# A change to a kernel

A Trainium2 kernel in raw Bass. Each change is traced through the code before it is run; then its result is given, and at the end why.

## The inputs

From the reference program:

~~~python
D_MODEL = 1024
BATCH = 1
SEQ = 256
DEPTH = 2
BLOCK = 128
A_WIDTH = D_MODEL // 2
A_HEAD_DIM = 64
A_HEADS = A_WIDTH // A_HEAD_DIM
A_KV_HEADS = A_HEADS // 4
WINDOW = 128
B_WIDTH = D_MODEL - A_WIDTH
SSM_GROUP = 16
SSM_GROUPS = B_WIDTH // SSM_GROUP
SSM_STATE = 64
DT_MIN = 0.001
DT_MAX = 0.1
C_WIDTH = D_MODEL
C_HEADS = A_HEADS
C_HEAD_DIM = C_WIDTH // C_HEADS
C_KV_HEADS = C_HEADS // 4
IDX_HEADS = 8
IDX_DIM = 64
TOPK_MAX = 256
NUM_BUCKETS = 32
REL_MAX_DIST = 1024
EPS = 1e-6
NEG_INF = -1e30
EVEN_SPLITS = (A_WIDTH, A_KV_HEADS * A_HEAD_DIM, A_KV_HEADS * A_HEAD_DIM, A_WIDTH, B_WIDTH, B_WIDTH)
ODD_SPLITS = (C_WIDTH, C_KV_HEADS * C_HEAD_DIM, C_KV_HEADS * C_HEAD_DIM, C_WIDTH,
              IDX_HEADS * IDX_DIM, IDX_DIM, IDX_HEADS)
N_EVEN = (DEPTH + 1) // 2
N_ODD = DEPTH // 2
GRID_W = 64
CTX_LEN = 256
N_MIXERS = 2
N_ATTN_LAYERS = (DEPTH + 1) // 2
N_SSM_LAYERS = DEPTH // 2
HEAD_DIM = 64
N_HEADS = D_MODEL // HEAD_DIM
N_KV_HEADS = N_HEADS // 4
def setup_inputs(seed=0):
    out = dict(first_inputs(seed))
    for name, value in second_inputs(seed + 1).items():
        if name != "x":
            out[name + "_2"] = value
    return out
def setup_inputs(seed=0):
    import zlib
    import numpy as np
    out = dict(_drawn_inputs(seed))
    spreads = {}
    factors = {'norm_g': 2.772,
     'ev_q_norm_g': 8.0,
     'ev_k_norm_g': 8.0,
     'ev_sinks': 4.818,
     'ev_ssm_log_dt': 3.976,
     'ev_ssm_a_re': 200.0,
     'ev_ssm_a_im': 4.087,
     'ev_ssm_b_re': 5.222,
     'ev_ssm_b_im': 5.128,
     'ev_ssm_c_re': 5.246,
     'ev_ssm_c_im': 5.494,
     'ev_glu_b': 8.0,
     'od_q_norm_g': 8.0,
     'od_k_norm_g': 8.0,
     'ada_b_2': 3.453,
     'norm_mix_g_2': 2.819,
     'norm_ffn_g_2': 2.704,
     'attn_sinks_2': 64.0,
     'ssm_conv_b_2': 64.0,
     'ssm_D_2': 120.782,
     'ssm_norm_g_2': 23.52}
    for name, (base, spread) in spreads.items():
        noise = np.random.default_rng([zlib.crc32(name.encode()), seed]).standard_normal(out[name].shape)
        drawn = base * np.exp(spread * noise) if base else spread * noise
        out[name] = __import__('jax').numpy.asarray(drawn.astype(out[name].dtype))
    for name, factor in factors.items():
        out[name] = (out[name] * factor).astype(out[name].dtype)
    return out
~~~

## The kernel

This version passes the check below. Parts that the changes do not touch are left out, as marked.

~~~python
import math
from contextlib import ExitStack
import numpy as np
import concourse.bass as bass
from concourse import mybir
F32 = mybir.dt.float32
BF16 = mybir.dt.bfloat16
F32R = mybir.dt.float32r
ACT = mybir.ActivationFunctionType
ALU = mybir.AluOpType
AX_X = mybir.AxisListType.X
P = 128
D = 1024
KT = D // P
L = 256
# ... lines 16 to 26 left out
FT = FF // P
FH = FT // 2
DI = 2048
DT_ = DI // P
GROUPS = 8
M_HEADS = 32
RING = 4
# ... lines 34 to 38 left out
PI2_B = round((TWO_PI - PI2_A) * 2 ** 20) / 2 ** 20
# ... lines 40 to 54 stand in the diff
    ("od_in", 24), ("qkv", 12), ("w_o", 8),
    ("ffn0a_in", 2 * FH), ("ffn0a_out", KT), ("ffn0b_in", 2 * FH), ("ffn0b_out", KT), ("ssm_dt", 1), ("ssm_in", 48),
    ("ffn1a_in", 2 * FH), ("ffn1a_out", KT), ("ffn1b_in", 2 * FH), ("ffn1b_out", KT),
]
LIN_TILES = [
# ... lines 60 to 73 left out
def bases(table):
    at, out = 0, {}
    for name, n in table:
        out[name] = at
        at += n
    return out
# ... lines 80 to 93 left out
    def link(self, ins):
        self.mark(ins)
        self.settle()
class Memory:
    def __init__(self, tensor, at=0):
        self.tensor, self.at = tensor, at
# ... lines 100 to 124 left out
def twice(ap):
    return ap.unsqueeze(1).to_broadcast([ap.shape[0], 2, ap.shape[1]])
def each(ap, n):
    return ap.unsqueeze(2).to_broadcast([ap.shape[0], ap.shape[1], n])
def program(nc, t):
    with ExitStack() as ctx:
        def sb(name, shape, dt=F32):
            return ctx.enter_context(nc.sbuf_tensor(name, shape, dt))
        sems = {}
        def sig(name):
# ... lines 135 to 141 stand in the diff
        ring = sb("ring", [P, RING, SLOT])
# ... lines 143 to 148 left out
        mod = sb("mod", [P, 2, 48, 2])
        modb = sb("modb", [P, 2, 48])
# ... lines 151 to 156 left out
        def places(*tensors):
            with ExitStack() as shared:
                return [shared.enter_context(nc.sbuf_tensor(n, s, dt)) for n, s, dt in tensors]
        arena, hn = places(("arena", [P, ARENA], F32), ("hn", [P, KT, 2 * L], F32))
        W_UNITS = 4
        hid_split, w_split, hn_hi, _, hn_lo = places(
# ... lines 163 to 165 left out
        _, od_hi, w_split_od = places(
            ("od_start", [P, 20480], F32), ("od_hi", [P, KT, L], F32R), ("w_split_od", [P, W_UNITS, 2, KT * P], F32R))
        od_lo = hn_lo[:, :, L:2 * L]
        _, rows_split, ident_split = places(
            ("rows_start", [P, 27648], F32), ("rows_split", [P, 2, L], F32R), ("ident_split", [P, 2 * M_HEADS], F32R))
        _, w_split_ssm = places(("ssm_start", [P, 18432], F32), ("w_split_ssm", [P, 2, 2, KT * P], F32R))
        whole_arena = sb("whole_arena", [P, ARENA + HN])
        lin = ctx.enter_context(nc.psum_tensor("lin", [P, RING, 2 * L], F32))
        aux = ctx.enter_context(nc.psum_tensor("aux", [P, AUX, 2 * L], F32))
        modp = ctx.enter_context(nc.psum_tensor("modp", [P, 2 * L], F32))
# ... lines 176 to 186 left out
        at = sq0_at = mem.at
        sq0 = mem.take(5, L)
        sq_end = mem.at
        mem.at = at
# ... lines 191 to 194 left out
        mem.at = max(end, sq_end)
# ... lines 196 to 206 left out
        mem.at = sq0_at + 5 * L
        c_tmp = [mem.take(SSM_TILES, STEPS, 16)]
        mem.at = sq0_at + 3 * EV_HEADS * P
# ... lines 210 to 253 left out
        at = mem.at
        sq1 = mem.take(10, L)
        end = mem.at
        mem.at = at
        pt1 = mem.take(OD_HEADS, 3 * P)
        mem.at = max(end, mem.at)
# ... lines 260 to 273 left out
        mem.at = 22528 + HN
# ... lines 275 to 280 left out
        at = mem.at
        xc = mem.take(DT_, L)
        mem.at = at
        state = mem.take(GROUPS, 2, L)
        bm = mem.take(GROUPS, 2 * L)
        cm = mem.take(GROUPS, L)
        x_tok = mem.take(QT, DI)
        at = mem.at
        xc_tok = mem.take(QT, DI)
        end = mem.at
        mem.at = at
        decay = [mem.take(2, 3 * L)]
        from_start = [mem.take(2, 2, L)]
        decay.append(mem.take(2, 3 * L))
        mem.at = end
# ... lines 296 to 319 left out
        def lin_count(tile):
            return tile + 1
        def full(eng, banks, tile, later=0):
            eng.wait_ge(sig(banks + "_full"), later + (lin_count(tile) if banks == "lin" else tile + 1))
# ... lines 324 to 326 left out
        def taken(eng, banks, tile, turns=0):
            sems_, n = (lin_free, RING) if banks == "lin" else (aux_free, AUX)
            eng.wait_ge(sems_[tile % n], turns + (tile // n + 1))
# ... lines 330 to 335 left out
        def cb_tile(g):
# ... lines 337 to 355 stand in the diff
        def by_power(ap, n):
# ... lines 357 to 361 left out
        def turn_u(act, own, quarters):
# ... lines 363 to 369 left out
            act.sem_inc(sig("u_turned"), 1)
        block = ctx.enter_context(nc.Block())
        @block.sync
# ... lines 373 to 380 stand in the diff
                        b, i = b + i * RING, 0
                    if b >= RING or not isinstance(i, int):
                        which, value = used[b - RING] if isinstance(i, int) else used[b]
# ... lines 384 to 390 stand in the diff
                    if b == RING + 1 and name == "ev_in":
                        sp.dma_start(kmat, t["kd"]).then_inc(sig("kd_in"), 16)
                    if b == RING + 2 and name == "ev_in":
                        for dst, const in ((pair[:], "pair"), (qk_g[:], "qk_g"), (sink[:], "sink"), (sc_c[:], "cc"),
                                           (glu_b[:], "glu_b"), (group_pick[:], "group_pick"), (modb[:], "modb"),
# ... lines 396 to 419 left out
        def chain(name):
            if name[:3] == "ssm":
                return "ssm_dt", w_split_ssm, 2, 0
            if name[:4] == "ffn1":
                return "ffn1a_in", w_split, W_UNITS, 0
            if name == "od_in":
# ... lines 426 to 435 stand in the diff
        def weights_hi(act, name, u):
            parts, w, b = unit(name, u)
            act.wait_ge(w_in[b % RING], 16 * (b // RING + 1))
            before = lin_of[name] + u - chain(name)[2]
            if before >= lin_of[chain(name)[0]]:
                full(act, "lin", before)
            act.activation(parts[:, 0], w, ACT.Copy).then_inc(sig("w_high"), 1)
        def weights_lo(dve, name, u):
            parts, w, _ = unit(name, u)
            dve.wait_ge(sig("w_high"), unit_of[name] + u + 1)
            dve.tensor_tensor(parts[:, 1], w, parts[:, 0].bitcast(F32), ALU.subtract).then_inc(sig("w_low"), 1)
        @block.gpsimd
        def _(pool):
# ... lines 449 to 476 left out
            taken(pool, "lin", lin_of["ffn0b_out"] + KT - 1)
            for dst, name in ((conv_w, "conv_w"), (tri, "tri")):
                pool.dma_start(dst, t[name]).then_inc(sig("ssm_in"), 16)
            def gate_y(n):
# ... lines 481 to 490 stand in the diff
                gate_y(n)
# ... lines 492 to 494 left out
        def ada_copies(act, first, n):
            for m in range(first, first + n):
                act.wait_ge(sig("ada_used"), 4 * m + 4)
# ... lines 498 to 504 stand in the diff
                if before is not None:
                    before(kt)
                if after is not None:
                    taken(act, "lin", lin_of[after] + kt)
                act.activation(hn[:, kt, 0:width], xres[:, kt, 0:width], ACT.Square).then_inc(sig("squares"), 1)
            if meanwhile is not None:
                meanwhile()
            tile = aux_of[f"norm{k}"]
            full(act, "aux", tile)
# ... lines 514 to 519 stand in the diff
                    act.wait_ge(sig("scaled"), KT * nth + kt + 1)
                    for s in range(width // L):
                        cols = hn[:, kt, s * L:(s + 1) * L]
                        by = mod[:, layer, chunk * KT + kt, s:s + 1]
                        if split:
                            act.activation(hn_hi[:, kt, s * L:(s + 1) * L], cols, ACT.Identity, bias=by)
                        ins = act.activation(cols, cols, ACT.Identity, bias=by)
                    ins.then_inc(sig("shifted" if split else "hn_ready"), 1)
# ... lines 528 to 540 left out
            full(act, "aux", tile)
            frees(act.activation(head_roots[:, 0:n], aux[:, tile % AUX, 0:n], ACT.Sqrt, scale=scale, bias=eps[:]),
                  "aux", tile)
# ... lines 544 to 549 left out
                full(dve, "aux", tile)
# ... lines 551 to 554 left out
                    frees(ins, "aux", tile)
# ... lines 556 to 558 left out
                full(act, "aux", tile)
                frees(act.activation(dst(m), src(aux[:, tile % AUX]), ACT.Copy), "aux", tile)
# ... lines 561 to 578 left out
        def second_block_scalar(act, own):
            full(act, "aux", aux_of["out1"] + 7)
# ... lines 581 to 587 stand in the diff
                if n + W_UNITS < 12:
                    weights_hi(act, "qkv", n + W_UNITS)
# ... lines 590 to 593 left out
            for i in range(AT_HEADS + 2):
# ... lines 595 to 603 left out
                            frees(ins, "aux", tile)
# ... lines 605 to 612 left out
                if 8 <= i < 11:
                    weights_hi(act, "w_o", i - 8)
            full(act, "lin", output_tile(7))
# ... lines 616 to 628 stand in the diff
            own.link(act.activation(dt_tmp, dt_tmp, ACT.Exp, scale=-1.0))
# ... lines 630 to 632 left out
                tile = lin_of["ssm_in"] + n
# ... lines 634 to 651 left out
                full(act, "aux", tile)
                frees(act.activation(state[:, g].rearrange("p a b -> p (a b)"), aux[:, tile % AUX, :], ACT.Copy),
                      "aux", tile)
# ... lines 655 to 658 left out
            for h in range(M_HEADS):
                between, since = decay[h // 2 % 3][:, h % 2], from_start[h // 2 % 3][:, h % 2]
# ... lines 661 to 664 left out
                for d, qt, lo_, hi_, at in (parts[0], parts[3]):
                    own.mark(act.activation(between[:, at:at + L], aux[:, tile % AUX, d * L:(d + 1) * L], ACT.Relu,
                                            bias=cols_g[:, 0, qt, d * 32 + h:d * 32 + h + 1]))
                own.settle()
# ... lines 669 to 674 stand in the diff
                square_y(n)
            roots(act, "y_norm", 2 * GROUPS, 1.0 / L)
# ... lines 677 to 683 stand in the diff
        def turned_copies(eng, name, n, dst, per_row, parity, copy):
            for q in range(parity, n, 2):
                tile = aux_of[name] + q
                full(eng, "aux", tile)
                out, src = dst[:, q // per_row, (q % per_row) * 2 * L:(q % per_row + 1) * 2 * L], aux[:, tile % AUX, :]
                frees(copy(out, src, ACT.Copy) if parity == 0 else copy(out, src), "aux", tile)
        def normed(dve, k, width, a, shifted=False, split=None):
            def low(kt):
                dve.wait_ge(sig("shifted"), KT * split + kt + 1)
# ... lines 693 to 695 left out
            taken(dve, "aux", tile)
            dve.reciprocal(rcol[:, 0:width // P], rcol[:, 0:width // P]).then_inc(sig("rms"), 1)
            full(dve, "aux", tile + 1)
            for kt in range(KT):
                for s in range(width // L):
                    cols = slice(s * L, (s + 1) * L)
# ... lines 702 to 710 left out
            frees(dve.tensor_copy(rcol[:, 0:1], rcol[:, 0:1]), "aux", tile + 1)
# ... lines 712 to 734 left out
                full(dve, "aux", tile)
# ... lines 736 to 743 left out
                    in1=add, op0=ALU.mult, op1=ALU.add), "aux", tile)
                if n in (1, 5):
                    for m in range(2 if n == 1 else 3):
                        taken(dve, "aux", tile - m)
                    maxima(dve, own, layer, n // 4, logits, stats, sinks)
        def gated_tile(dve, tile, n, layer, chunk, parts):
            full(dve, "lin", tile)
            for s in range(parts):
                cols = slice(s * L, (s + 1) * L)
# ... lines 753 to 761 left out
        def modulated(dve, own, k, width, layer, chunk, split=None):
# ... lines 763 to 784 left out
        def convolve(dve, own, n):
            tile = lin_of["ssm_in"] + n
# ... lines 787 to 796 left out
            own.link(dve.scalar_tensor_tensor(out=dst[:, :, 1:L], in0=src[:, :, 0:L - 1], scalar=w(0),
# ... lines 798 to 808 stand in the diff
                weights_lo(dve, "qkv", u)
# ... lines 810 to 819 left out
                full(dve, "aux", tile)
                frees(tt(rope_tmp, aux[:, tile % AUX].rearrange("p (a b) -> p a b", a=2), twice(rope_cs[:, 1, :]),
                         ALU.mult), "aux", tile)
                own.link(tt(part, part, twice(rope_cs[:, 0, :]), ALU.mult))
                taken(dve, "aux", tile)
                own.link(tt(part, part, rope_tmp, ALU.add))
            dve.sem_inc(sig("roped"), 1)
# ... lines 827 to 830 left out
                        full(dve, "aux", tile)
# ... lines 832 to 857 left out
            weights_lo(dve, "w_o", 3)
            for n in range(KT):
                weights_lo(dve, *(("w_o", n + W_UNITS) if n < W_UNITS else ("ffn0a_in", n - W_UNITS)))
                gated_tile(dve, lin_of["w_o"] + n, n, 0, 2, 2)
            for n in range(RING):
                taken(dve, "lin", lin_of["w_o"] + KT - 1 - n)
            modulated(dve, own, 3, 2 * L, 0, 3, 1)
# ... lines 865 to 870 stand in the diff
# ... lines 871 to 886 left out
            dve.wait_ge(sig("ssm_in"), 32)
# ... lines 888 to 931 left out
            for i in range(DT_ + 3):
# ... lines 933 to 935 left out
                    full(dve, "aux", tile)
# ... lines 937 to 945 left out
                    frees(tt(c[:, 2, P:L], products[:, 3 * P:4 * P], tri[:, 1], ALU.mult), "aux", tile)
                for h in range(2 * i, 2 * i + 2) if i < DT_ else ():
                    tile = bc_tile(h)
                    full(dve, "aux", tile)
# ... lines 950 to 955 left out
                for h in range(2 * i - 2, 2 * i) if 1 <= i <= DT_ else ():
                    taken(dve, "aux", cb_tile(h // 4))
                    dve.wait_ge(sig("decays"), h + 1)
                    for d, qt, lo_, hi_, at in parts:
                        m = decay[(i - 1) % 3][:, h % 2, at:at + hi_ - lo_]
# ... lines 961 to 966 stand in the diff
            inverses(dve, "y_norm", 2 * GROUPS)
            for n in range(DT_):
                tile = aux_of["over_y_norm"] + n // 4
                full(dve, "aux", tile)
                ins = stt(out=ys[:, n], in0=ys[:, n], scalar=ssm_cols[:, 1, n:n + 1],
# ... lines 972 to 981 stand in the diff
        def _(act):
# ... lines 983 to 1009 left out
                    tile = lin_of["ev_in"] + n
# ... lines 1011 to 1037 left out
            for h in range(2):
                tile = aux_of["s5_y"] + h
                full(act, "aux", tile)
# ... lines 1041 to 1046 left out
                late = u_parts[:, 2 * h:2 * h + 2, :, 2:4]
# ... lines 1048 to 1061 stand in the diff
                act.wait_ge(sig("hn_ready"), KT + kt + 1)
                act.activation(od_hi[:, kt, :], hn[:, kt, 0:L], ACT.Copy).then_inc(sig("od_high"), 1)
            for m in range(2, W_UNITS):
                weights_hi(act, "od_in", m)
            into = [ki] + [qi[:, n] for n in range(4)] + [k1[:, n] for n in range(2)] + \
                [v1[:, n] for n in range(2)] + [q1[:, n] for n in range(8)] + [gate1[:, n] for n in range(8)]
            for n, dst in enumerate(into):
                tile = lin_of["od_ki"] + n
# ... lines 1070 to 1078 left out
                if n >= 6 and n % 2 == 0 and (n - 6) // 2 < 6:
                    m = (n - 6) // 2
                    tile = aux_of["index"] + m
                    full(act, "aux", tile)
# ... lines 1083 to 1101 stand in the diff
            own = Count(dve, sig("dve_own"))
# ... lines 1103 to 1163 left out
            for n in range(2):
                rows, cols = group_rows(n)
# ... lines 1166 to 1174 left out
            dve.sem_inc(sig("b_ready"), 1)
# ... lines 1176 to 1189 left out
            dve.sem_inc(sig("c_ready"), 1)
# ... lines 1191 to 1232 left out
            for h in range(2):
# ... lines 1234 to 1245 left out
                dve.sem_inc(sig("s5_x"), 1)
# ... lines 1247 to 1251 left out
                full(dve, "aux", tile)
# ... lines 1253 to 1259 left out
                full(dve, "aux", tile)
                frees(tt(cat[:, n, :], aux[:, tile % AUX, 0:L], gate_a[:, n, :], ALU.mult), "aux", tile)
            for n in range(4):
                tile = lin_of["glu"] + 2 * n
# ... lines 1264 to 1278 left out
            full(dve, "aux", tile)
            frees(ts(wi, aux[:, tile % AUX, 0:16].rearrange("p (a b) -> p a b", a=2), OD_HEADS ** -0.5, None,
                     ALU.mult), "aux", tile)
            taken(dve, "aux", tile)
# ... lines 1283 to 1312 left out
            for n in range(8):
                tile = aux_of["out1"] + n
                full(dve, "aux", tile)
                frees(tt(q1[:, n, :], aux[:, tile % AUX, 0:L], gate1[:, n, :], ALU.mult), "aux", tile)
            add_to_x("od_out")
            second_block_vector(dve, own)
        @block.tensor
        def _(pe):
# ... lines 1321 to 1325 left out
                pe.wait_ge(sems_[tile % n], tile // n)
# ... lines 1327 to 1333 stand in the diff
                    pe.wait_ge(w_in[b % RING], (i + (b // RING + 1)) * 16)
                    for j in range(tiles):
                        tile = tile0 + k * tiles + j
                        bank = tile % RING
                        if not isinstance(i, int) or tile + i * RING * tiles >= RING:
                            pe.wait_ge(lin_free[bank], i * tiles + tile // RING)
                        for kt in range(kts):
                            at = (j * kts + kt) * m
                            if norm is not None and isinstance(i, int) and i == k == j == 0:
                                pe.wait_ge(sig("hn_ready"), KT * norm + kt + 1)
# ... lines 1344 to 1349 left out
            def split_unit(name, u, kts, x, width, m=P, waits=None):
                parts, _, _ = unit(name, u)
                tile = lin_of[name] + u
                begin("lin", tile)
                pe.wait_ge(sig("w_low"), unit_of[name] + u + 1)
                for kt in range(kts):
                    if waits is not None:
# ... lines 1357 to 1367 left out
            def ada_groups(n):
                pe.wait_ge(sig("ada_copied"), n + 1)
                for j in range(2):
                    at = L + 16 * n + 8 * j
                    ins = mm(modp[:, at:at + 8], ada_sb[:, j * P:(j + 1) * P], group_pick[:], start=True, stop=True)
# ... lines 1373 to 1384 stand in the diff
                        for q in range(4):
                            at = (4 * part + q) * L
                            ins = mm(modp[32 * q:32 * q + 32, 0:L], sc_c[:, kt, :], ring[:, b % RING, at:at + L],
                                     start=kt == 0, stop=kt == KT - 1)
                    ins.then_inc(sig("ada_used"), 1)
                ada_at[0] += blocks
            def head_sums(name, groups, parts, src, squares=None):
                tile = aux_of[name]
                begin("aux", tile)
# ... lines 1394 to 1408 left out
                        begin("aux", tile)
# ... lines 1410 to 1419 left out
            def norm(k, width, between=None):
                tile = aux_of[f"norm{k}"]
                begin("aux", tile)
                pe.wait_ge(sig("square_sums"), k + 1)
                for n in range(width // P):
                    ins = mm(aux[:, tile % AUX, n:n + 1], hn[:, 0, n * P:(n + 1) * P], ones[:, 0:1], start=True, stop=True)
                fills(ins, "aux")
                if between is not None:
                    between()
                begin("aux", tile + 1)
                pe.wait_ge(sig("rms"), k + 1)
                for n in range(width // P):
                    ins = mm(aux[:, (tile + 1) % AUX, n * P:(n + 1) * P], rcol[:, n:n + 1].to_broadcast([P, P]),
                             ident[:], start=True, stop=True)
                fills(ins, "aux")
# ... lines 1435 to 1439 left out
            def ev_in(first, end):
# ... lines 1441 to 1444 left out
                        tile = lin_of["ev_in"] + 2 * n + j
# ... lines 1446 to 1457 left out
                begin("aux", tile)
# ... lines 1459 to 1471 left out
                    begin("aux", tile)
# ... lines 1473 to 1480 left out
                begin("aux", tile)
# ... lines 1482 to 1496 left out
                begin("aux", tile)
# ... lines 1498 to 1508 left out
                begin("aux", tile)
# ... lines 1510 to 1522 left out
                    begin("aux", tile)
# ... lines 1524 to 1533 left out
                    begin("aux", tile)
# ... lines 1535 to 1547 left out
            for j in range(4):
                tile = aux_of["out0"] + j
                begin("aux", tile)
                for s in range(2):
                    h = j + 4 * s
                    taken(pe, "aux", aux_of["probs0"] + h)
                    rows = slice(64 * s, 64 * s + 64)
                    mm(aux[rows, tile % AUX, 0:L], v_tok[:, 0, rows], pt[:, h, 0:L], start=True, stop=False)
# ... lines 1556 to 1569 stand in the diff
                begin("aux", tile)
                taken(pe, "lin", lin_of["od_ki"])
# ... lines 1572 to 1575 left out
            def index(n):
                if not 2 <= n < 8:
                    return
                m = n - 2
                tile = aux_of["index"] + m
                begin("aux", tile)
                if m == 0:
                    taken(pe, "lin", lin_of["od_in"] + 3)
                qt, heads, width = index_heads(m)
                for q, h in enumerate(heads):
                    ins = mm(aux[:, tile % AUX, q * width:(q + 1) * width],
                             half(qi[:, h // 2, qt * P:(qt + 1) * P], h % 2), half(ki, h % 2)[:, 0:width],
                             start=True, stop=True)
                fills(ins, "aux")
            def between(n):
# ... lines 1591 to 1616 stand in the diff
                taken(pe, "aux", aux_of["probs1"] + h)
                cols = slice((h // 4) * P, (h // 4 + 1) * P)
                mm(aux[:, tile % AUX, 0:L], v_tok1[:, 0, cols], pt1[:, h, 0:L], start=True, stop=False)
                ins = mm(aux[:, tile % AUX, P:L], v_tok1[:, 1, cols], pt1[:, h, L:3 * P], start=False, stop=True)
                fills(ins, "aux")
            for n in range(AUX):
# ... lines 1623 to 1629 stand in the diff
                taken(pe, "lin", lin_of["qkv"] + 11 - n)
            for n in range(5):
                tile = aux_of["rope"] + n
                begin("aux", tile)
                part = (k2 if n == 0 else q2[:, 2 * n - 2:2 * n])[:, :, 0:L]
                fills(mm(aux[:, tile % AUX, :], rope_perm, part, start=True, stop=True), "aux")
            for n in range(2):
                tile = aux_of["v_tok2"] + n
                begin("aux", tile)
# ... lines 1639 to 1644 left out
            for i in range(AT_HEADS + 3):
# ... lines 1646 to 1650 left out
                        begin("aux", tile)
                        mm(aux[:, tile % AUX, :], q[:, qt * P:(qt + 1) * P], k, start=True, stop=False)
                        cut = slice((1 - qt) * P, (2 - qt) * P)
                        fills(mm(aux[:, tile % AUX, cut], ident_b, mask_b2[:, qt, :], start=False, stop=True), "aux")
                    tile = score_tile(i, 2)
                    begin("aux", tile)
# ... lines 1657 to 1660 left out
                if i >= 4 and i % 2 == 0:
# ... lines 1662 to 1667 left out
                    for tokens_, kts in ((slice(0, L), range(4)), (slice(L, 2 * L), range(4, 6))):
                        for kt in kts:
                            for s in range(2):
                                rows = slice(64 * s, 64 * s + 64)
                                cols = slice((n // 4) * P + 64 * s, (n // 4) * P + 64 * s + 64)
# ... lines 1673 to 1689 left out
            for n in range(8):
# ... lines 1691 to 1697 stand in the diff
                    split_linear(f"ffn{n}{'ab'[half_]}_out", FH, lambda kt: (hid_split[:, 0, kt, 0:width],
# ... lines 1699 to 1705 stand in the diff
                width = 2 * L if tile < 24 else L
                split_unit("ssm_in", tile, KT, lambda kt: (hn_hi[:, kt, 0:width], hn_lo[:, kt, 0:width]), width)
            pe.wait_ge(sig("dt_rows"), 1)
            tile = aux_of["ssm_rows"]
            begin("aux", tile)
# ... lines 1711 to 1719 left out
                    begin("aux", tile)
# ... lines 1721 to 1732 left out
                begin("aux", tile)
# ... lines 1734 to 1739 left out
            turn("x_tok", 8, 4, lambda n: ys[:, n, :])
# ... lines 1741 to 1746 stand in the diff
                        tile = cb_tile(g)
                        begin("aux", tile)
# ... lines 1749 to 1754 left out
                        begin("aux", tile)
# ... lines 1756 to 1761 left out
                if i >= 2:
# ... lines 1763 to 1766 left out
                    pe.wait_ge(sig("c_decayed"), 2 * n + 2)
# ... lines 1768 to 1791 left out
def layout(i):
# ... lines 1793 to 1797 left out
    o["ev_in"] = host_tiles(np.concatenate([u, k, v, q[:, pair_q], ga[:, pair_q], gb], axis=1), 2)
    w = i["ev_w_out"][0]
    o["ev_out"] = host_tiles(np.concatenate([w[:512][pair_q], w[512:]]), 2)
    w = i["ev_glu_w"][0]
    o["glu"] = host_tiles(np.concatenate([w[:, s * 512 + n * P:s * 512 + (n + 1) * P] for n in range(4) for s in range(2)],
                                         axis=1), 4)
    w = i["od_w_in"][0]
    q, k, v, g, qi, ki, wi = np.split(w, np.cumsum([1024, 256, 256, 1024, 512, 64]), axis=1)
    small = np.concatenate([ki, wi], axis=1).reshape(KT, P, SMALL)
    o["od_small"] = small.transpose(1, 0, 2).reshape(1, P, KT * SMALL)
    o["od_in"] = host_tiles(np.concatenate([qi, k, v, q, g], axis=1), 2)
# ... lines 1809 to 1816 stand in the diff
    o["cc"] = np.concatenate([cc, np.zeros((P, KT, 30), np.float32)], axis=2)
    o["group_pick"] = (np.arange(P)[:, None] == (32 * np.arange(4)[:, None] + np.arange(2)).reshape(1, 8)).astype(np.float32)
    twice_ = lambda g: np.concatenate([g, g])
    o["qk_g"] = np.stack([twice_(i["ev_q_norm_g"][0]), twice_(i["ev_k_norm_g"][0]), i["od_q_norm_g"][0],
# ... lines 1821 to 1838 left out
    o["qkv"] = host_tiles(np.concatenate([k, v, q[:, slots]], axis=1), 2)
    o["w_o"] = host_tiles(i["attn_w_o_2"][0][slots], 2)
# ... lines 1841 to 1845 left out
        for half, at in (("a", 0), ("b", FH)):
            o[f"ffn{n}{half}_in"] = into[at:at + FH]
            o[f"ffn{n}{half}_out"] = host_tiles(i["ffn_w_down_2"][n][at * P:(at + FH) * P], 1)
    z, xs, bm, cm, dt = np.split(i["ssm_w_in_2"][0], np.cumsum([DI, DI, 1024, 1024]), axis=1)
    o["ssm_in"] = host_tiles(np.concatenate([bm, xs, cm, z], axis=1), 2)
    o["ssm_dt"] = dt.reshape(KT, P, 64).transpose(1, 0, 2).reshape(1, P, KT * 64)
    o["ssm_out"] = host_tiles(i["ssm_w_out_2"][0], 1)
    taps = np.concatenate([i["ssm_conv_w_2"][0], i["ssm_conv_b_2"]])
    xs, bm, cm = np.split(taps, [DI, DI + 1024], axis=1)
# ... lines 1855 to 1892 left out
~~~

## The check

Each version is built for the chip and then run in the instruction-level simulator with its race detector on. The run must end, and the outputs must be finite and agree with the reference within bounds. A version can fail by a data race, a semaphore race, a deadlock, NaN or inf, wrong values, a read of memory that it has not written, or a refusal by the build. The simulator fills memory that was never written with NaN and refuses most reads of bytes that still belong to an earlier tile.

## Change 1, to the kernel above

~~~diff
--- before.py
+++ after.py
@@ -40,15 +40,17 @@
 PI2_C = TWO_PI - PI2_A - PI2_B
 SMALL = 64 + OD_HEADS
 STREAM = [
-    ("ev_in", 9, 2 * KT * P), ("ada0", 8, 2 * KT * P), ("glu", 2, 4 * 4 * P), ("ev_out", 4, 2 * KT * P),
-    ("ada1", 8, 2 * KT * P), ("od_small", 1, KT * SMALL), ("od_in", 24, 2 * KT * P), ("ada2", 20, 2 * KT * P),
-    ("od_out", 4, 2 * KT * P), ("qkv", 6, 2 * KT * P), ("w_o", 4, 2 * KT * P),
-    ("ffn0a_in", FH, 2 * KT * P), ("ffn0a_out", KT, FH * P), ("ffn0b_in", FH, 2 * KT * P), ("ffn0b_out", KT, FH * P),
-    ("ssm_dt", 1, KT * 2 * M_HEADS), ("ssm_in", 24, 2 * KT * P), ("ssm_out", KT, DT_ * P),
-    ("ffn1a_in", FH, 2 * KT * P), ("ffn1a_out", KT, FH * P), ("ffn1b_in", FH, 2 * KT * P), ("ffn1b_out", KT, FH * P),
+    ("ev_in", 9, 2 * KT * P), ("glu", 2, 4 * 4 * P), ("ev_out", 4, 2 * KT * P), ("ada", 4, 2 * KT * P),
+    ("od_small", 1, KT * SMALL), ("od_in", 12, 2 * KT * P), ("ada", 20, 2 * KT * P), ("od_out", 4, 2 * KT * P),
+    ("qkv", 2, 2 * KT * P), ("ada", 4, 2 * KT * P), ("qkv", 4, 2 * KT * P), ("w_o", 4, 2 * KT * P),
+    ("ffn0a_in", 2, 2 * KT * P), ("ada", 4, 2 * KT * P), ("ffn0a_in", FH - 2, 2 * KT * P),
+    ("ffn0a_out", KT, FH * P), ("ffn0b_in", FH, 2 * KT * P), ("ffn0b_out", KT, FH * P),
+    ("ssm_dt", 1, KT * 2 * M_HEADS), ("ssm_in", 1, 2 * KT * P), ("ada", 4, 2 * KT * P), ("ssm_in", 23, 2 * KT * P),
+    ("ada", 8, 2 * KT * P), ("ssm_out", KT, DT_ * P),
+    ("ffn1a_in", 2, 2 * KT * P), ("ada", 4, 2 * KT * P), ("ffn1a_in", FH - 2, 2 * KT * P),
+    ("ffn1a_out", KT, FH * P), ("ffn1b_in", FH, 2 * KT * P), ("ffn1b_out", KT, FH * P),
 ]
 SLOT = 2 * KT * P
-ADA_AT = {"ada0": 0, "ada1": 8, "od_in": 16, "ada2": 28}
 STEPS = 4
 CHUNKS = L // STEPS
 SPLIT = [
@@ -135,7 +137,11 @@
             if name not in sems:
                 sems[name] = ctx.enter_context(nc.semaphore(name))
             return sems[name]
-        block_of = bases([(n, c) for n, c, _ in STREAM])
+        blocks_of, b = {}, 0
+        for name, n, _ in STREAM:
+            blocks_of.setdefault(name, []).extend(range(b, b + n))
+            b += n
+        block_of = {name: blocks[0] for name, blocks in blocks_of.items()}
         lin_of = bases(LIN_TILES)
         aux_of = bases(AUX_TILES)
         unit_of = bases(SPLIT)
@@ -337,19 +343,20 @@
             return aux_of["ssm_heads"] + 5 * g
         def bc_tile(h):
             return aux_of["ssm_heads"] + 5 * (h // 4) + 1 + h % 4
-        used = []
+        used, seen = [], {}
         for name, n, _ in STREAM:
-            if name == "od_in":
-                used += [("ada_used", ADA_AT[name] + m // 2 + 1) if m % 2 else ("w_low", unit_of[name] + m + 2)
-                         for m in range(n)]
-            elif name in unit_of:
-                used += [("w_low", unit_of[name] + dict(SPLIT)[name] // n * (m + 1)) for m in range(n)]
-            elif name[:3] == "ada":
-                used += [("ada_used", ADA_AT[name] + m + 1) for m in range(n)]
-            else:
-                stage = {"od_small": "od_ki"}.get(name, name)
-                tiles = dict(LIN_TILES)[stage] // n
-                used += [("lin_full", lin_count(lin_of[stage] + tiles * (m + 1) - 1)) for m in range(n)]
+            first = seen.get(name, 0)
+            seen[name] = first + n
+            count = len(blocks_of[name])
+            for m in range(first, first + n):
+                if name in unit_of:
+                    used.append(("w_low", unit_of[name] + dict(SPLIT)[name] // count * (m + 1)))
+                elif name == "ada":
+                    used.append(("ada_used", m + 1))
+                else:
+                    stage = {"od_small": "od_ki"}.get(name, name)
+                    tiles = dict(LIN_TILES)[stage] // count
+                    used.append(("lin_full", lin_count(lin_of[stage] + tiles * (m + 1) - 1)))
         def index_heads(m):
             return (1, (m % 2 + 4 * (m // 2), m % 2 + 4 * (m // 2) + 2), L) if m < 4 else \
                 (0, range(m - 4, OD_HEADS, 2), P)
@@ -373,8 +380,10 @@
         def _(sp):
             for n in range(4):
                 sp.dma_start(xres[:, 2 * n:2 * n + 2, 0:L], t["x"][:, 2 * n:2 * n + 2]).then_inc(sig(f"x_in{n}"), 16)
+            b0, loaded = 0, {}
             for name, n, cols in STREAM:
-                first = block_of[name]
+                first, skip = b0, loaded.get(name, 0)
+                b0, loaded[name] = b0 + n, skip + n
                 def load(i, k):
                     b = first + k
                     if isinstance(i, int):
@@ -384,7 +393,7 @@
                         if not isinstance(i, int):
                             value = value + (i - 1) * (used[b + RING][1] - used[b][1])
                         sp.wait_ge(sig(which), value)
-                    at = b - first + i * RING
+                    at = skip + b - first + i * RING
                     source = t[name][at] if isinstance(i, int) else \
                         t[name][bass.ds(at, 1)].rearrange("a p n -> p (a n)")
                     sp.dma_start(ring[:, b % RING, 0:cols], source).then_inc(w_in[b % RING], 16)
@@ -426,10 +435,9 @@
                 return name, w_split_od, W_UNITS, 0
             return ("qkv", w_split, W_UNITS, 0) if name == "qkv" else ("w_o", w_split, W_UNITS, 1)
         def unit(name, u):
-            n, cols = next((n, c) for x, n, c in STREAM if x == name)
-            every = 2 if name == "od_in" else 1
-            per_block = dict(SPLIT)[name] // n * every
-            b, cols = block_of[name] + u // per_block * every, cols // per_block
+            n, cols = len(blocks_of[name]), next(c for x, _, c in STREAM if x == name)
+            per_block = dict(SPLIT)[name] // n
+            b, cols = blocks_of[name][u // per_block], cols // per_block
             first, memory, places_, shift = chain(name)
             parts = memory[:, (unit_of[name] + u - unit_of[first] + shift) % places_, :, 0:cols]
             return parts, ring[:, b % RING, u % per_block * cols:(u % per_block + 1) * cols], b
@@ -481,10 +489,6 @@
                 taken(pool, "lin", lin_of["ssm_y"] + n)
                 nc.gpsimd.tensor_tensor(ys[:, n], ys[:, n], zs[:, n], ALU.mult).then_inc(sig("y_gated"), 1)
             for h in range(M_HEADS):
-                taken(pool, "aux", bc_tile(h))
-                since = from_start[h // 2 % 3][:, h % 2]
-                nc.gpsimd.tensor_tensor(since, since, twice(cm[:, h // 4, :]), ALU.mult)\
-                    .then_inc(sig("c_decayed"), 1)
                 if h % 2 and h >= 9:
                     gate_y(h // 2 - 4)
             for n in range(DT_ - 4, DT_):
@@ -498,7 +502,7 @@
                 if m:
                     act.wait_ge(sig("ada_summed"), m)
                 act.activation(ada_sb[:], modp[:, 0:L], ACT.Copy).then_inc(sig("ada_copied"), 1)
-        def act_norm(act, k, width, after=None, shift=None, split=False, meanwhile=None, before=None):
+        def act_norm(act, k, width, after=None, shift=None, split=False, meanwhile=None, before=None, later=None):
             for kt in range(KT):
                 if k == 0 and kt % 2 == 0:
                     act.wait_ge(sig(f"x_in{kt // 2}"), 16)
@@ -514,6 +518,8 @@
             n = width // P
             frees(act.activation(rcol[:, 0:n], aux[:, tile % AUX, 0:n], ACT.Sqrt, scale=1.0 / D, bias=eps[:]), "aux",
                   tile)
+            if later is not None:
+                ada_copies(act, later, 1)
             if shift is not None:
                 layer, chunk, nth = shift
                 for kt in range(KT):
@@ -581,7 +587,7 @@
             for u in range(W_UNITS):
                 weights_hi(act, "qkv", u)
             act.wait_ge(sig("ctx_in"), 16)
-            act_norm(act, 2, 2 * L, "od_out", (0, 0, 0), True)
+            act_norm(act, 2, 2 * L, "od_out", (0, 0, 0), True, later=6)
             into = [k2[:, n] for n in range(2)] + [v2[:, n] for n in range(2)] + [q2[:, n] for n in range(8)]
             for n, dst in enumerate(into):
                 tile = lin_of["qkv"] + n
@@ -616,13 +622,13 @@
             weights_hi(act, "w_o", 3)
             def next_weights(n):
                 weights_hi(act, *(("w_o", n + W_UNITS) if n < W_UNITS else ("ffn0a_in", n - W_UNITS)))
-            act_norm(act, 3, 2 * L, "w_o", (0, 3, 1), True, before=next_weights)
+            act_norm(act, 3, 2 * L, "w_o", (0, 3, 1), True, before=next_weights, later=7)
             ffn_scalar(act, 0, 2 * L)
             def first_weights():
                 full(act, "lin", lin_of["ffn0b_out"] + KT - 1)
                 weights_hi(act, "ssm_dt", 0)
                 weights_hi(act, "ssm_in", 0)
-            act_norm(act, 4, 2 * L, "ffn0b_out", (1, 0, 2), True, first_weights)
+            act_norm(act, 4, 2 * L, "ffn0b_out", (1, 0, 2), True, first_weights, later=8)
             weights_hi(act, "ssm_in", 1)
             weights_hi(act, "ssm_in", 2)
             act.wait_ge(sig("dt_abs"), 1)
@@ -669,6 +675,8 @@
                 act.activation(between, between, ACT.Exp, scale=-1.0).then_inc(sig("decays"), 1)
                 frees(act.activation(since.rearrange("p a b -> p (a b)"), aux[:, tile % AUX, :], ACT.Exp, scale=-1.0),
                       "aux", tile)
+                if h % 16 == 10:
+                    ada_copies(act, 9 + h // 16, 1)
                 if h % 2 and h >= 13:
                     square_y(h // 2 - 6)
             for n in range(DT_ - 6, DT_):
@@ -677,7 +685,7 @@
             taken(act, "aux", aux_of["y_norm"])
             for u in range(W_UNITS):
                 weights_hi(act, "ffn1a_in", u)
-            act_norm(act, 5, L, "ssm_out", (1, 3, 3), True)
+            act_norm(act, 5, L, "ssm_out", (1, 3, 3), True, later=11)
             ffn_scalar(act, 1, L)
             act_norm(act, 6, L, "ffn1b_out")
         parts = ((0, 0, 0, L, 0), (0, 1, P, L, L), (1, 0, 0, P, 3 * P), (1, 1, 0, L, 4 * P))
@@ -798,11 +806,16 @@
                                               in1=dst[:, :, 1:L], op0=ALU.mult, op1=ALU.add))
             frees(dve.scalar_tensor_tensor(out=dst[:, :, 0:L - 1], in0=src[:, :, 1:L], scalar=w(2),
                                            in1=dst[:, :, 0:L - 1], op0=ALU.mult, op1=ALU.add), "lin", tile)
+        def modulations(dve, own, first, n):
+            dve.wait_ge(sig("ada_summed"), first + n)
+            tiles = slice(8 * first, 8 * (first + n))
+            own.link(dve.tensor_tensor(
+                mod[:].rearrange("p a b c -> p (a b) c")[:, tiles],
+                modp[:, L:L + 192].rearrange("p (a b) -> p a b", b=2)[:, tiles],
+                each(modb[:].rearrange("p a b -> p (a b)")[:, tiles], 2), ALU.add))
         def second_block_vector(dve, own):
             tt, ts, stt = dve.tensor_tensor, dve.tensor_scalar, dve.scalar_tensor_tensor
-            dve.wait_ge(sig("ada_summed"), 12)
-            own.link(tt(mod[:].rearrange("p a b c -> p (a b) c"), modp[:, L:L + 192].rearrange("p (a b) -> p a b", b=2),
-                        each(modb[:].rearrange("p a b -> p (a b)"), 2), ALU.add))
+            modulations(dve, own, 0, 6)
             own.mark(dve.tensor_copy(nsink2[:, 0, :], nsink2_in[:]))
             own.mark(ts(nsink2[:, 1, :], nsink2_in[:], -1.0, None, ALU.mult))
             for u in range(W_UNITS):
@@ -865,6 +878,7 @@
             ffn_vector(dve, 0, 2 * L)
             weights_lo(dve, "ssm_dt", 0)
             weights_lo(dve, "ssm_in", 0)
+            modulations(dve, own, 6, 2)
             modulated(dve, own, 4, 2 * L, 1, 0, 2)
             weights_lo(dve, "ssm_in", 1)
             tile = lin_of["ssm_dt"]
@@ -961,6 +975,9 @@
                         ins = stt(out=m, in0=m, scalar=cols_g[:, 1, qt, d * 32 + h:d * 32 + h + 1],
                                   in1=cb[:, h // 4 % 2, at // L, at % L:at % L + hi_ - lo_], op0=ALU.mult, op1=ALU.mult)
                     ins.then_inc(sig("mixed"), 1)
+                    taken(dve, "aux", bc_tile(h))
+                    since = from_start[(i - 1) % 3][:, h % 2]
+                    tt(since, since, twice(cm[:, h // 4, :]), ALU.mult).then_inc(sig("c_decayed"), 1)
                 if 3 <= i < DT_ + 2:
                     y_out(i - 3)
             y_out(DT_ - 1)
@@ -972,10 +989,12 @@
                           in1=aux[:, tile % AUX, n // 2 % 2 * L:(n // 2 % 2 + 1) * L], op0=ALU.mult, op1=ALU.mult)
                 if n % 4 == 3:
                     frees(ins, "aux", tile)
+            modulations(dve, own, 8, 3)
             gated_add(dve, own, "ssm_out", 1, 2, 1)
             for u in range(W_UNITS):
                 weights_lo(dve, "ffn1a_in", u)
             modulated(dve, own, 5, L, 1, 3, 3)
+            modulations(dve, own, 11, 1)
             ffn_vector(dve, 1, L)
             normed(dve, 6, L, lambda kt, s: g2[:, 4, kt:kt + 1])
         @block.scalar
@@ -1048,14 +1067,12 @@
                 frees(act.activation(late, late, ACT.Gelu_apprx_tanh), "aux", tile)
             copies(act, "probs0", EV_HEADS, lambda ps: ps[:, 0:3 * P], lambda h: pt[:, h, :])
             ev_tiles(14, 18)
-            ada_copies(act, 0, 2)
             for n in range(4):
                 tile = lin_of["glu"] + 2 * n + 1
                 full(act, "lin", tile)
                 frees(act.activation(qa[:, n], lin[:, tile % RING, 0:L], ACT.Sigmoid, bias=glu_b[:, 4 + n:5 + n]),
                       "lin", tile)
-            act_norm(act, 1, L, "ev_out", meanwhile=lambda: ada_copies(act, 2, 1))
-            ada_copies(act, 3, 1)
+            act_norm(act, 1, L, "ev_out", later=0)
             for m in range(2):
                 weights_hi(act, "od_in", m)
             for kt in range(KT):
@@ -1083,19 +1100,17 @@
                     if m >= 2:
                         act.wait_ge(sig("rel_used"), m - 1)
                     frees(act.activation(rel[:, m % 2], aux[:, tile % AUX], ACT.Relu, scale=64 ** -0.5), "aux", tile)
-                if n >= 8 and n % 8 == 0:
-                    ada_copies(act, 3 + n // 8, 1)
             taken(act, "lin", lin_of["od_in"] + 23)
             own.mark(act.activation(sq1[:, 0:2, :], k1, ACT.Square))
             act.activation(sq1[:, 2:10, :], q1, ACT.Square).then_inc(sig("squares_qk1"), 1)
-            ada_copies(act, 7, 1)
+            ada_copies(act, 1, 1)
             roots(act, "kq_norm1", 20, 1.0 / P)
             copies(act, "v_tok1", 1, lambda ps: ps, lambda n: v_tok1.rearrange("p a b -> p (a b)"))
-            ada_copies(act, 8, 2)
+            ada_copies(act, 2, 2)
             softmax_exps(act, own, 1, (lh0, lh1), small, False)
-            ada_copies(act, 10, 1)
+            ada_copies(act, 4, 1)
             copies(act, "probs1", OD_HEADS, lambda ps: ps[:, 0:3 * P], lambda h: pt1[:, h, :])
-            ada_copies(act, 11, 1)
+            ada_copies(act, 5, 1)
             second_block_scalar(act, own)
         @block.vector
         def _(dve):
@@ -1327,7 +1342,7 @@
             def fills(ins, banks):
                 ins.then_inc(sig(banks + "_full"), 1)
             def linear(name, stage, tiles, kts, rhs, width=L, m=P, norm=None, ready=None):
-                count = dict((x, y) for x, y, _ in STREAM)[name]
+                count = len(blocks_of[name])
                 first, tile0 = block_of[name], lin_of[stage]
                 def one(i, k):
                     b = first + k
@@ -1373,12 +1388,9 @@
                 ins.then_inc(sig("ada_summed"), 1)
             def ada(blocks):
                 for n in range(ada_at[0], ada_at[0] + blocks):
-                    b = block_of["ada0"] + n if n < 8 else block_of["ada1"] + n - 8 if n < 16 else \
-                        block_of["od_in"] + 2 * (n - 16) + 1 if n < 28 else block_of["ada2"] + n - 28
+                    b = blocks_of["ada"][n]
                     if n == 0:
                         pe.wait_ge(sig("silu_c"), 1)
-                    elif n % 4 == 0:
-                        ada_groups(n // 4 - 1)
                     pe.wait_ge(w_in[b % RING], 16 * (b // RING + 1))
                     for part in range(2):
                         kt = n % 4 * 2 + part
@@ -1556,14 +1568,14 @@
                     ins = mm(aux[rows, tile % AUX, P:L], v_tok[:, 1, rows], pt[:, h, L:3 * P], start=False, stop=True)
                 fills(ins, "aux")
             ev_in(7, 9)
-            ada(8)
             for h in range(2):
                 taken(pe, "aux", aux_of["s5_y"] + h)
             linear("glu", "glu", 4, 4, lambda kt: u[:, kt, :])
             pe.wait_ge(sig("cat_ready"), 4)
             linear("ev_out", "ev_out", 2, KT, lambda kt: cat[:, kt, :])
-            ada(4)
-            norm(1, L, between=lambda: ada(4))
+            ada(2)
+            norm(1, L, between=lambda: ada(2))
+            ada_groups(0)
             linear("od_small", "od_ki", 1, KT, lambda kt: hn[:, kt, 0:L], m=SMALL, norm=1)
             def wi_tokens():
                 tile = aux_of["wi"]
@@ -1591,26 +1603,30 @@
                 if n == 0:
                     wi_tokens()
                 index(n)
-                ada(1)
             for n in range(12):
                 for m in (2 * n, 2 * n + 1):
                     split_unit("od_in", m, KT, lambda kt: (od_hi[:, kt, :], od_lo[:, kt, :]), L,
                                waits=("od_low", 0) if m == 0 else None)
                 between(n)
             ada(4)
+            ada_groups(1)
             pe.wait_ge(sig("squares_qk1"), 1)
             head_sums("kq_norm1", [[n] for n in range(10)], 1, lambda n: sq1[:, n, :])
             ada(2)
             head_rows("kq_norm1", 10, 1)
             tokens("v_tok1", lambda n: v1[:, n], 2)
             ada(2)
+            ada_groups(2)
             for n in range(5):
                 taken(pe, "aux", aux_of["over_kq_norm1"] + n)
             scores(1, lambda h, qt: q1[:, h, qt * P:(qt + 1) * P], lambda h: k1[:, h // 4, :])
-            ada(8)
+            ada(4)
+            ada_groups(3)
+            ada(4)
+            ada_groups(4)
             transposed_probs(1, (lh0, lh1))
             ada(4)
-            ada_groups(11)
+            ada_groups(5)
             for h in range(OD_HEADS):
                 tile = aux_of["out1"] + h
                 begin("aux", tile)
@@ -1623,7 +1639,9 @@
                 taken(pe, "aux", aux_of["out1"] + OD_HEADS - 1 - n)
             linear("od_out", "od_out", 2, KT, lambda kt: q1[:, kt, :])
             both = slice(0, 2 * L)
-            norm(2, 2 * L)
+            ada(2)
+            norm(2, 2 * L, between=lambda: ada(2))
+            ada_groups(6)
             split_linear("qkv", KT, lambda kt: (hn_hi[:, kt, :], hn_lo[:, kt, :]), 2 * L, ("hn_ready", KT * 2))
             pe.wait_ge(sig("at_in"), 48)
             for n in range(RING):
@@ -1691,7 +1709,9 @@
                 taken(pe, "lin", output_tile(n))
             split_linear("w_o", KT, lambda kt: (hn_hi[:, kt, :], out_lo[:, kt, :]), 2 * L)
             def feed_forward(n, k, width):
-                norm(k, width)
+                ada(2)
+                norm(k, width, between=lambda: ada(2))
+                ada_groups(7 if n == 0 else 11)
                 for half_ in range(2):
                     split_linear(f"ffn{n}{'ab'[half_]}_in", KT, lambda kt: (hn_hi[:, kt, 0:width], hn_lo[:, kt, 0:width]),
                                  width, ("hn_ready", KT * k) if half_ == 0 else None)
@@ -1699,7 +1719,9 @@
                                                                           hid_split[:, 1, kt, 0:width]),
                                  width, ("hid_ready", n * FT + half_ * FH))
             feed_forward(0, 3, 2 * L)
-            norm(4, 2 * L)
+            ada(2)
+            norm(4, 2 * L, between=lambda: ada(2))
+            ada_groups(8)
             split_unit("ssm_dt", 0, KT, lambda kt: (hn_hi[:, kt, :], hn_lo[:, kt, :]), 2 * L, 2 * M_HEADS,
                        ("hn_ready", KT * 4))
             for tile in range(48):
@@ -1741,6 +1763,10 @@
             for n in range(AUX):
                 taken(pe, "aux", aux_of["x_tok"] + 7 - n)
             for i in range(DT_ + 2):
+                if i in (8, 16):
+                    ada_groups(8 + i // 8)
+                if i % 8 < 4 and i < DT_:
+                    ada(1)
                 if i < DT_:
                     g = i // 2
                     if i % 2 == 0:
@@ -1809,8 +1835,7 @@
     o["od_out"] = host_tiles(i["od_w_out"][0], 2)
     ada = np.concatenate([i["ada_w_2"][n].reshape(4, 2, P, 6, 2, 4, P).transpose(3, 0, 2, 1, 5, 4, 6).reshape(24, P, KT * L)
                           for n in range(2)])
-    o["ada0"], o["ada1"], o["ada2"] = ada[0:8], ada[8:16], ada[28:48]
-    o["od_in"] = np.stack([o["od_in"], ada[16:28]], axis=1).reshape(24, P, KT * L)
+    o["ada"] = ada
     o["gcol"] = columns(i["norm_g"])
     o["modb"] = columns(i["ada_b_2"])
     cc = np.stack([i["c_2"][0], i["c_ctx_2"]]).reshape(2, KT, P).transpose(2, 1, 0)
~~~

### Trace

1. Hunks in order.
- `STREAM`: one name `ada` in eight segments (4, 20, 4, 4, 4, 8, 4 blocks), other names cut around them; `od_in` is 12 blocks.
- `blocks_of`, `block_of`: global block numbers per name.
- `used`: the release condition of each ring slot.
- sync loader: `skip` into the DRAM tensor.
- `unit`: block from `blocks_of[name][u // per_block]`.
- gpsimd loses the `c_decayed` multiply; DVE gains it.
- `act_norm` gains `later`, one `ada_copies`, reading `modp[:, 0:L]`.
- ACT calls: `later=6,7,8,11`, and copies 9 and 10 inside the head loop.
- `modulations`: DVE reads a slice of `modp`, adds `modb`, writes `mod`.
- first-block ACT: copies renumbered 0 to 5.
- PE: `ada`, explicit `ada_groups`, `norm(..., between=...)`.
- host: `o["ada"]`, plain `o["od_in"]`.

2. Block counting. Do the `ada` calls on PE total 48 and end each group before the next? Block 1: `ada(2)`+`ada(2)`, `ada_groups(0)`; `ada(4)`, groups 1; 2+2, groups 2; 4, groups 3; 4, groups 4; 4, groups 5. Second block: 2+2 for groups 6, 7 and 8; in the scan, `i % 8 < 4` gives four blocks for i=0..3 and four for i=8..11, with `8 + i // 8` = 9 at i=8 (before its `ada(1)`) and 10 at i=16; 2+2, groups 11. Total 48. Each `ada_groups(n)` waits `ada_copied` n+1 before the next start at `kt == 0`. The accumulation is intact.

3. `used` and the DRAM index. `blocks_of["ada"]` has 48 entries, `used` gives `("ada_used", m + 1)` with m global, and `ins.then_inc(sig("ada_used"), 1)` sits outside the `part` loop, so it counts once per block. `ada_copies` waits `4 * m + 4`, which agrees. `at = skip + b - first` continues a name over its segments. `od_in` has 24 // 12 = 2 units per block and its host array is now made by `host_tiles(..., 2)` alone. Host `ada` stacks 24 + 24 blocks of KT*L = 2048 columns, the slot width. These close.

4. First block, waits. Stream order is `ev_out` 0..3, ada 0..3, `od_small`. Ada 0..3 reuse the slots of `ev_out` 0..3, whose matmuls precede `ada(2)` on PE. `act_norm(1, later=0)` waits `ada_used` 4; PE reaches it in `between`, before it waits for `rms`. Copy 3 on ACT waits `ada_used` 16, after `scores` on PE; the old copy 9 waited 40, also after `scores`, so `softmax_exps` stands in the same relation. Copy 4 comes after `softmax_exps`, before PE's `transposed_probs`, which needs those exponentials anyway. No cycle in these printed waits.

5. Norm 2. Order: `od_out` 0..3, `qkv` 0,1, ada 24..27. Slot predecessors: ada 24 -> `od_out` 2, 25 -> `od_out` 3, 26 -> `qkv` 0, 27 -> `qkv` 1. Ada 27 waits `w_low` for four `qkv` units. DVE issues `weights_lo(dve, "qkv", u)` for all `W_UNITS` = 4 near the start of `second_block_vector`, before its norm, and ACT's four `weights_hi` come before `act_norm(act, 2, ...)`. PE's `between` therefore gets its blocks. Closed.

6. Norm 3. Order: `w_o` 0..3, `ffn0a_in` 0,1, ada 28..31. Ada 30 waits two `ffn0a_in` units, ada 31 four. DVE's loop over n runs `("ffn0a_in", n - W_UNITS)` for n=4..7, units 0..3, before `modulated(dve, own, 3, ...)`; ACT's `next_weights` runs in the squares loop before the norm's aux wait. Four units are ready. Closed.

7. Norm 4. Order: `ffn0b_out` ...6, 7, `ssm_dt`, `ssm_in` 0, ada 32..35, `ssm_in` 1... Predecessors: 32 -> `ffn0b_out` 6, 33 -> `ffn0b_out` 7, 34 -> `ssm_dt`, 35 -> `ssm_in` block 0. What does ada 35 wait for? `used` gives `unit_of["ssm_in"] + 48 // 24 * (0 + 1)`, that is `unit_of["ssm_in"] + 2`: both units 0 and 1 must have their low part.

8. Who supplies unit 1? DVE's order is `weights_lo(dve, "ssm_dt", 0)`, `weights_lo(dve, "ssm_in", 0)`, `modulations(dve, own, 6, 2)`, `modulated(dve, own, 4, 2 * L, 1, 0, 2)`, and only then `weights_lo(dve, "ssm_in", 1)`. Before `modulated` returns, `w_low` stands at `unit_of["ssm_in"] + 1`, one short. ACT likewise issues `weights_hi(act, "ssm_in", 1)` after `act_norm(act, 4, ...)`; `first_weights` does units `ssm_dt` 0 and `ssm_in` 0 only.

9. Does norm 4 need ada 35? PE runs `norm(4, 2 * L, between=lambda: ada(2))`. The first `ada(2)` takes 32 and 33; `between` takes 34 and 35, waiting `w_in[b % RING]` for 35. Only after it does PE reach `begin("aux", tile + 1)` and fill that tile. `normed` on DVE does `full(dve, "aux", tile + 1)` before scaling. The body of `modulated` is left out, but its norm index k=4 is the only one that supplies `rms` for this PE norm. ACT also stops: `later=8` waits `ada_used` 36, counting block 35.

10. The ring of waits: sync waits for `w_low` + 2 before loading ada 35; DVE waits for aux tile+1 before unit 1's `weights_lo`; PE waits for ada 35 before that tile. ACT waits for PE's `ada_used`, so it never splits unit 1. Only `weights_lo` raises `w_low` in the printed lines. No schedule breaks it. Norms 2 and 3 avoided this because their chains had four units split beforehand; the ssm chain has 2 places, and one is taken by `ssm_dt`.

11. PSUM bank of `modp`. It is [P, 512] fp32, one bank. `modulations(dve, own, 0, 6)` waits only `ada_summed` 6 and reads columns L..L+95, while PE may already run ada 24 into columns 0..L-1. Nothing orders these two. The bytes are disjoint, but the Trainium skill's PSUM page says a TensorE write and a VectorE read of one bank and quadrant collide even at disjoint columns. Ada 24 must first be loaded, 1 MiB behind the `qkv` blocks, and the DVE read follows soon after the last `od_out` tile, so an overlap is possible and not certain. The same holds at `modulations(dve, own, 6, 2)`.

12. `mod` contents. Groups 0..5 are layer 0; 6 and 7 precede norm 4's use of layer 1 chunks 0 and 1; 8..10 precede `gated_add(..., 1, 2, 1)` and norm 5; 11 precedes `ffn_vector(dve, 1, L)`. The columns `16 * n` match tiles `8 * first`. Closed.

13. The moved multiply: DVE does `taken(dve, "aux", bc_tile(h))`, which ACT frees with its Exp of `since`, then raises `c_decayed` in head order, one per head, and PE's `2 * n + 2` still counts. All operands are SBUF. Closed.

14. Weighing: the `modp` bank overlap is earlier in program order but depends on timing and on disjoint columns; the cycle at norm 4 holds on every schedule. The forecast is a hang: PE, DVE, ACT and sync stop at norm 4 with ada block 35 never loaded.

Verdict before the run: it deadlocks (chance of passing: 4 in 100).

### Result

The version failed with a data race.

~~~text
PsumBankConflict: PSUM bank conflict (core 0): DVE READ(modp) and the earlier PE WRITE(modp) both use PSUM bank 7, partitions 0-31, and nothing orders them: the earlier instruction is PE instruction #1556 and engine DVE is only synchronized with PE instructions through #1551.
Prior Instruction I-7315 :  PE Matmult out=[dt.float32@modp_set:[[512, 32], [1, 256]]] in=[dt.float32@ring_set+5120:[[8192, 128], [1, 256]], dt.float32@sc_c_set+32:[[256, 128], [1, 32]]] start_tensor_calc=False stop_tensor_calc=False tile_size=(128, 32) tile_position=(0, 0) 
Current Instruction I-3485 : DVE TensorTensor wait:S[ada_summed]>=6 out=[dt.float32@mod_set:[[192, 128], [1, 96]]] in=[dt.float32@modp_set+256:[[512, 128], [1, 96]], dt.float32@modb_set:[[96, 128], [1, 48], [0, 2]]] op=AluOpType.add  update:S[dve_own]++1
~~~

## Trying a fix

Step 11: PE #1556 is ada 24's matmul into `modp` columns 0 to 255; I-3485 is DVE's `modulations(dve, own, 0, 6)`, columns 256 to 351. PE must wait for those reads, likewise before ada 32 and 44. Steps 7 to 10's cycle needs mending too.

~~~diff
--- before.py
+++ after.py
@@ -46,5 +46,5 @@
     ("ffn0a_in", 2, 2 * KT * P), ("ada", 4, 2 * KT * P), ("ffn0a_in", FH - 2, 2 * KT * P),
     ("ffn0a_out", KT, FH * P), ("ffn0b_in", FH, 2 * KT * P), ("ffn0b_out", KT, FH * P),
-    ("ssm_dt", 1, KT * 2 * M_HEADS), ("ssm_in", 1, 2 * KT * P), ("ada", 4, 2 * KT * P), ("ssm_in", 23, 2 * KT * P),
+    ("ada", 4, 2 * KT * P), ("ssm_dt", 1, KT * 2 * M_HEADS), ("ssm_in", 24, 2 * KT * P),
     ("ada", 8, 2 * KT * P), ("ssm_out", KT, DT_ * P),
     ("ffn1a_in", 2, 2 * KT * P), ("ada", 4, 2 * KT * P), ("ffn1a_in", FH - 2, 2 * KT * P),
@@ -814,4 +814,5 @@
                 modp[:, L:L + 192].rearrange("p (a b) -> p a b", b=2)[:, tiles],
                 each(modb[:].rearrange("p a b -> p (a b)")[:, tiles], 2), ALU.add))
+            dve.sem_inc(sig("mods_read"), 1)
         def second_block_vector(dve, own):
             tt, ts, stt = dve.tensor_tensor, dve.tensor_scalar, dve.scalar_tensor_tensor
@@ -877,7 +878,7 @@
             modulated(dve, own, 3, 2 * L, 0, 3, 1)
             ffn_vector(dve, 0, 2 * L)
+            modulations(dve, own, 6, 2)
             weights_lo(dve, "ssm_dt", 0)
             weights_lo(dve, "ssm_in", 0)
-            modulations(dve, own, 6, 2)
             modulated(dve, own, 4, 2 * L, 1, 0, 2)
             weights_lo(dve, "ssm_in", 1)
@@ -1390,4 +1391,6 @@
                 for n in range(ada_at[0], ada_at[0] + blocks):
                     b = blocks_of["ada"][n]
+                    if n in (24, 32, 44):
+                        pe.wait_ge(sig("mods_read"), (24, 32, 44).index(n) + 1)
                     if n == 0:
                         pe.wait_ge(sig("silu_c"), 1)
~~~

`own.link` settles the read before `mods_read` rises, so ada 24, 32 and 44 start after it. Ada 32 to 35 now replace `ffn0b_out` 4 to 7, and `ssm_dt` and `ssm_in` 0 replace ada 32 and 33, used before norm 4. `modulations(dve, own, 6, 2)` must therefore precede both splits, or a new cycle forms. The left-out waits of the scan, where DVE took over a multiply, remain the main risk; passing is likelier than not. Chance of passing: 77 in 100.

The patched version passed the check.

The pass confirms that `mods_read` orders both accesses. Nothing tested the norm 4 hang or either of its hunks alone, and the patched version was not run on a chip. The patch cures the race and keeps the change. The wait before `ada` 44 appears to be spare: PE cannot start the fifth `ssm_out` tile until DVE has freed the first in `gated_add`, which comes after `modulations(dve, own, 8, 3)`. That rests on left-out lines of `gated_add`, as the use of `own.link` rests on the left-out body of `settle`. The patch gives up overlap: `ada` 24 and 32 wait for a DVE read, and `ssm_dt` and `ssm_in` 0 load only once `ada` 32 and 33 are used. `modulations(dve, own, 11, 1)` needs no wait, since no `ada` block follows it.

## Why change 1 failed

The Trainium skill's PSUM page sets the rule: two engines must be kept apart by bank and quadrant, not by address. Before the change the one read waited for `ada_summed` 12, after the last `ada` write, so it needed no signal back to PE.

A run on the chip could be harmed: that page gives status 1004 and wrong read data if the two accesses overlap; whether they overlap was not run.

The trace in hindsight. Step 11 found the pair: "Nothing orders these two." Step 14 then set it second, because it "depends on timing and on disjoint columns". Neither ground holds for this check. The race detector objects to a missing order, so the failure was certain, and step 11's own PSUM citation says that disjoint columns do not help. The pair comes at norm 2, before norm 4, so it is met first.

Step 1 miscounts: it says "eight segments", but `STREAM` and the step's own list of counts give seven, which total 48 blocks.

Steps 7 to 10 stand on recount. The hang is likely real but was not run, since the race stopped the version earlier. The patched version does not have it: `ada` 32 to 35 stand before `ssm_dt` and take the slots of `ffn0b_out` 4 to 7, so no `ada` block that norm 4 needs waits for a split of the ssm weights.

To carry over. When a change splits one late PSUM read into several reads among continuing matmuls, look for an order from each read to the next write by another engine in the same bank and quadrant, by a wait of its own or through waits already there. A missing order between two engines' accesses to one PSUM bank and quadrant counts as a certain failure under a race detector if the run reaches both, unless another fault stops it earlier.
